# Expert weight prefetch schedule: which expert uses the side buffers, ring load order on the sync queue, and activation table warming

A Trainium2 kernel in raw Bass, reviewed for correctness before it was run.

## The reference

~~~python
import math
import jax, jax.numpy as jnp
from jax import lax
import numpy as np
D_MODEL = 1024
BATCH = 1
SEQ = 256
DEPTH = 1
DEC_BATCH = 8
DEC_SEQ = 1
PAST_LEN = 2048
PAGE_SIZE = 128
POOL_WIDTH = D_MODEL // 2
POOL_GROUPS = 4
POOL_GROUP_DIM = POOL_WIDTH // POOL_GROUPS
POOL_WINDOWS = (2, 4, 8, 16)
POOL_HIST = max(POOL_WINDOWS) - 1
MLSTM_WIDTH = D_MODEL - POOL_WIDTH
MLSTM_HEADS = 4
HEAD_DIM = MLSTM_WIDTH // MLSTM_HEADS
CHUNK = 128
MIX_WIDTH = POOL_WIDTH + MLSTM_WIDTH
IN_COLS = POOL_WIDTH + 4 * MLSTM_WIDTH + 2 * MLSTM_HEADS
N_EXPERTS = 32
TOP_K = 4
D_FF = D_MODEL
SWIGLU_ALPHA = 1.702
SWIGLU_LIMIT = 7.0
MOE_BLOCK = 128
PLE_DIM = 256
DN_ALPHA = (2 * DEPTH) ** 0.25
DN_BETA = (8 * DEPTH) ** -0.25
LN_EPS = 1e-5
F32 = jnp.float32
kernel_name = 'hybrid_pool_mlstm_moe_deepnorm_step'
def layer_norm(x, g, b):
    xf = x.astype(F32)
    mu = jnp.mean(xf, -1, keepdims=True)
    var = jnp.mean(jnp.square(xf - mu), -1, keepdims=True)
    return ((xf - mu) * lax.rsqrt(var + LN_EPS) * g.astype(F32) + b.astype(F32)).astype(x.dtype)
def head_norm(h, g):
    mu = jnp.mean(h, -1, keepdims=True)
    var = jnp.mean(jnp.square(h - mu), -1, keepdims=True)
    return (h - mu) * lax.rsqrt(var + LN_EPS) * g.reshape(MLSTM_HEADS, HEAD_DIM).astype(F32)
def pool_mix(u, hist, pos0, w_pool, pool_scale):
    B, T, _ = u.shape
    ext = jnp.concatenate([hist.astype(u.dtype), u], axis=1)
    cs = jnp.cumsum(ext.astype(F32), axis=1)
    cs = jnp.pad(cs, ((0, 0), (1, 0), (0, 0)))
    cs = cs.reshape(B, POOL_HIST + 1 + T, POOL_GROUPS, POOL_GROUP_DIM)
    pos = pos0 + jnp.arange(T, dtype=jnp.int32)
    base = POOL_HIST + 1
    means = []
    for g, w in enumerate(POOL_WINDOWS):
        s = cs[:, base:, g] - cs[:, base - w:base - w + T, g]
        cnt = jnp.minimum(pos + 1, w).astype(F32)
        means.append(s / cnt[None, :, None])
    mean = jnp.stack(means, axis=2)
    z = mean - u.reshape(B, T, POOL_GROUPS, POOL_GROUP_DIM).astype(F32)
    out = jnp.einsum('btgc,gcd->btgd', z, w_pool.astype(F32)).reshape(B, T, POOL_WIDTH)
    out = out * pool_scale.astype(F32)
    return out.astype(u.dtype), ext[:, -POOL_HIST:]
def mlstm_chunk(carry, inp):
    C, n, m = carry
    q, k, v, ig, lf = inp
    L = q.shape[2]
    F = jnp.cumsum(lf, axis=-1)
    causal = jnp.tril(jnp.ones((L, L), dtype=bool))
    logD = F[..., :, None] - F[..., None, :] + ig[..., None, :]
    logD = jnp.where(causal, logD, -jnp.inf)
    inter = m[..., None] + F
    m_t = jnp.maximum(inter, jnp.max(logD, axis=-1))
    Dw = jnp.exp(logD - m_t[..., None])
    sc = jnp.exp(inter - m_t)
    qk = jnp.einsum('bhtk,bhsk->bhts', q, k) * Dw
    num = jnp.einsum('bhts,bhsv->bhtv', qk, v) + sc[..., None] * jnp.einsum('bhvk,bhtk->bhtv', C, q)
    den = jnp.sum(qk, axis=-1) + sc * jnp.einsum('bhk,bhtk->bht', n, q)
    h = num / jnp.maximum(jnp.abs(den), jnp.exp(-m_t))[..., None]
    m_new = m_t[..., -1]
    wk = jnp.exp(ig + F[..., -1:] - F - m_new[..., None])
    decay = jnp.exp(m + F[..., -1] - m_new)
    C_new = decay[..., None, None] * C + jnp.einsum('bhsv,bhsk->bhvk', v * wk[..., None], k)
    n_new = decay[..., None] * n + jnp.einsum('bhs,bhsk->bhk', wk, k)
    return (C_new, n_new, m_new), h
def mlstm(q, k, v, ig, lf, C0, n0, m0):
    B, T, H, dh = q.shape
    L = min(CHUNK, T)
    nc = T // L
    k = k * (dh ** -0.5)
    def to_chunks(a):
        a = a.astype(F32).reshape((B, nc, L) + a.shape[2:])
        return jnp.swapaxes(jnp.moveaxis(a, 1, 0), 2, 3)
    xs = (to_chunks(q), to_chunks(k), to_chunks(v), to_chunks(ig), to_chunks(lf))
    carry0 = (C0.astype(F32), n0.astype(F32), m0.astype(F32))
    (C, n, m), hs = lax.scan(mlstm_chunk, carry0, xs)
    h = jnp.transpose(hs, (1, 0, 3, 2, 4)).reshape(B, T, H, dh)
    return h, C, n, m
def moe(xf, w_router, b_router, w1, b1, w2, b2):
    N, D = xf.shape
    logits = xf.astype(F32) @ w_router.astype(F32) + b_router.astype(F32)
    top_v, top_e = lax.top_k(logits, TOP_K)
    gates = jax.nn.softmax(top_v, axis=-1)
    A = N * TOP_K
    e_flat = top_e.reshape(A).astype(jnp.int32)
    g_flat = gates.reshape(A)
    tok = jnp.arange(A, dtype=jnp.int32) // TOP_K
    order = jnp.argsort(e_flat)
    e_sorted = e_flat[order]
    counts = jnp.bincount(e_flat, length=N_EXPERTS)
    padded = (counts + MOE_BLOCK - 1) // MOE_BLOCK * MOE_BLOCK
    start = jnp.cumsum(counts) - counts
    ends_p = jnp.cumsum(padded)
    pstart = ends_p - padded
    dest = pstart[e_sorted] + jnp.arange(A, dtype=jnp.int32) - start[e_sorted]
    n_blocks = (A + MOE_BLOCK - 1) // MOE_BLOCK + N_EXPERTS
    P = n_blocks * MOE_BLOCK
    slot_tok = jnp.zeros((P,), jnp.int32).at[dest].set(tok[order])
    slot_gate = jnp.zeros((P,), F32).at[dest].set(g_flat[order])
    block_start = jnp.arange(n_blocks, dtype=jnp.int32) * MOE_BLOCK
    block_exp = jnp.minimum(jnp.searchsorted(ends_p, block_start, side='right'), N_EXPERTS - 1)
    def run_block(args):
        e, toks, g = args
        xb = xf[toks]
        h = xb @ w1[e] + b1[e]
        glu = jnp.minimum(h[:, ::2], SWIGLU_LIMIT)
        lin = jnp.clip(h[:, 1::2], -SWIGLU_LIMIT, SWIGLU_LIMIT)
        a = glu * jax.nn.sigmoid(SWIGLU_ALPHA * glu) * (lin + 1)
        out = a @ w2[e] + b2[e]
        return out * g[:, None].astype(out.dtype)
    outs = lax.map(run_block, (block_exp, slot_tok.reshape(n_blocks, MOE_BLOCK),
                               slot_gate.reshape(n_blocks, MOE_BLOCK)))
    return jnp.zeros_like(xf).at[slot_tok].add(outs.reshape(P, D).astype(xf.dtype))
def decoder_layer(x, p, hist, C0, n0, m0, pos0, w_in, b_i, b_f, w_pool, pool_scale, mh_g, w_out,
                  ln1_g, ln1_b, w_router, b_router, w_mlp1, b_mlp1, w_mlp2, b_mlp2,
                  ln2_g, ln2_b, w_ple, w_ple_gate):
    B, T, D = x.shape
    proj = x @ w_in
    M = MLSTM_WIDTH
    cuts = [POOL_WIDTH, POOL_WIDTH + M, POOL_WIDTH + 2 * M, POOL_WIDTH + 3 * M,
            POOL_WIDTH + 4 * M, POOL_WIDTH + 4 * M + MLSTM_HEADS]
    u, q, k, v, o, gi, gf = jnp.split(proj, cuts, axis=-1)
    pool_out, hist_new = pool_mix(u, hist, pos0, w_pool, pool_scale)
    hs = (B, T, MLSTM_HEADS, HEAD_DIM)
    ig = gi.astype(F32) + b_i.astype(F32)
    lf = jax.nn.log_sigmoid(gf.astype(F32) + b_f.astype(F32))
    h, C, n, m = mlstm(q.reshape(hs), k.reshape(hs), v.reshape(hs), ig, lf, C0, n0, m0)
    h = jax.nn.sigmoid(o.astype(F32)) * head_norm(h, mh_g).reshape(B, T, M)
    mix = jnp.concatenate([pool_out, h.astype(x.dtype)], axis=-1) @ w_out
    x1 = layer_norm(DN_ALPHA * x + mix, ln1_g, ln1_b)
    ff = moe(x1.reshape(B * T, D), w_router, b_router, w_mlp1, b_mlp1, w_mlp2, b_mlp2).reshape(B, T, D)
    x2 = layer_norm(DN_ALPHA * x1 + ff, ln2_g, ln2_b)
    y = x2 + jax.nn.sigmoid(x2 @ w_ple_gate) * (p.astype(x2.dtype) @ w_ple)
    return y, hist_new, C, n, m
def setup_inputs(seed: int = 0) -> dict:
    key = jax.random.key(seed)
    ks = jax.random.split(key, 27)
    def nrm(k, shape, s):
        return s * jax.random.normal(k, shape, F32)
    H, dh = MLSTM_HEADS, HEAD_DIM
    return {
        'x_prompt': nrm(ks[0], (BATCH, SEQ, D_MODEL), 1.0),
        'x_sample': nrm(ks[1], (DEC_BATCH, DEC_SEQ, D_MODEL), 1.0),
        'state_pool': nrm(ks[2], (DEPTH, DEC_BATCH, POOL_HIST, POOL_WIDTH), 1.0),
        'state_mlstm_C': nrm(ks[3], (DEPTH, DEC_BATCH, H, dh, dh), 0.1),
        'state_mlstm_n': nrm(ks[4], (DEPTH, DEC_BATCH, H, dh), 0.1),
        'state_mlstm_m': nrm(ks[5], (DEPTH, DEC_BATCH, H), 0.5),
        'p_prompt': nrm(ks[6], (DEPTH, BATCH, SEQ, PLE_DIM), 1.0),
        'p_sample': nrm(ks[7], (DEPTH, DEC_BATCH, DEC_SEQ, PLE_DIM), 1.0),
        'w_in': nrm(ks[8], (DEPTH, D_MODEL, IN_COLS), D_MODEL ** -0.5),
        'b_i': nrm(ks[9], (DEPTH, H), 0.1),
        'b_f': jax.random.uniform(ks[10], (DEPTH, H), F32, 3.0, 6.0),
        'w_pool': nrm(ks[11], (DEPTH, POOL_GROUPS, POOL_GROUP_DIM, POOL_GROUP_DIM), POOL_GROUP_DIM ** -0.5),
        'pool_scale': 1.0 + nrm(ks[12], (DEPTH, POOL_WIDTH), 0.1),
        'mh_g': 1.0 + nrm(ks[13], (DEPTH, MLSTM_WIDTH), 0.1),
        'w_out': nrm(ks[14], (DEPTH, MIX_WIDTH, D_MODEL), DN_BETA * MIX_WIDTH ** -0.5),
        'ln1_g': 1.0 + nrm(ks[15], (DEPTH, D_MODEL), 0.1),
        'ln1_b': nrm(ks[16], (DEPTH, D_MODEL), 0.02),
        'w_router': nrm(ks[17], (DEPTH, D_MODEL, N_EXPERTS), D_MODEL ** -0.5),
        'b_router': nrm(ks[18], (DEPTH, N_EXPERTS), 0.01),
        'w_mlp1': nrm(ks[19], (DEPTH, N_EXPERTS, D_MODEL, 2 * D_FF), D_MODEL ** -0.5),
        'b_mlp1': nrm(ks[20], (DEPTH, N_EXPERTS, 2 * D_FF), 0.02),
        'w_mlp2': nrm(ks[21], (DEPTH, N_EXPERTS, D_FF, D_MODEL), DN_BETA * D_FF ** -0.5),
        'b_mlp2': nrm(ks[22], (DEPTH, N_EXPERTS, D_MODEL), 0.02),
        'ln2_g': 1.0 + nrm(ks[23], (DEPTH, D_MODEL), 0.1),
        'ln2_b': nrm(ks[24], (DEPTH, D_MODEL), 0.02),
        'w_ple': nrm(ks[25], (DEPTH, PLE_DIM, D_MODEL), DN_BETA * PLE_DIM ** -0.5),
        'w_ple_gate': nrm(ks[26], (DEPTH, D_MODEL, D_MODEL), D_MODEL ** -0.5),
    }
def reference(x_prompt, x_sample, state_pool, state_mlstm_C, state_mlstm_n, state_mlstm_m,
              p_prompt, p_sample, w_in, b_i, b_f, w_pool, pool_scale, mh_g, w_out,
              ln1_g, ln1_b, w_router, b_router, w_mlp1, b_mlp1, w_mlp2, b_mlp2,
              ln2_g, ln2_b, w_ple, w_ple_gate):
    yp, ys = x_prompt, x_sample
    pool_p, C_p, n_p, m_p = [], [], [], []
    pool_s, C_s, n_s, m_s = [], [], [], []
    for i in range(DEPTH):
        wts = (w_in[i], b_i[i], b_f[i], w_pool[i], pool_scale[i], mh_g[i], w_out[i],
               ln1_g[i], ln1_b[i], w_router[i], b_router[i], w_mlp1[i], b_mlp1[i],
               w_mlp2[i], b_mlp2[i], ln2_g[i], ln2_b[i], w_ple[i], w_ple_gate[i])
        hist0 = jnp.zeros((BATCH, POOL_HIST, POOL_WIDTH), yp.dtype)
        C0 = jnp.zeros((BATCH, MLSTM_HEADS, HEAD_DIM, HEAD_DIM), F32)
        n0 = jnp.zeros((BATCH, MLSTM_HEADS, HEAD_DIM), F32)
        m0 = jnp.zeros((BATCH, MLSTM_HEADS), F32)
        yp, hp, Cp, np_, mp = decoder_layer(yp, p_prompt[i], hist0, C0, n0, m0, 0, *wts)
        ys, hs, Cs, ns, ms = decoder_layer(ys, p_sample[i], state_pool[i], state_mlstm_C[i],
                                           state_mlstm_n[i], state_mlstm_m[i], PAST_LEN, *wts)
        pool_p.append(hp); C_p.append(Cp); n_p.append(np_); m_p.append(mp)
        pool_s.append(hs); C_s.append(Cs); n_s.append(ns); m_s.append(ms)
    new_pool_prompt = jnp.stack(pool_p)
    new_C_prompt = jnp.stack(C_p)
    new_n_prompt = jnp.stack(n_p)
    new_m_prompt = jnp.stack(m_p)
    new_pool_sample = jnp.stack(pool_s)
    new_C_sample = jnp.stack(C_s)
    new_n_sample = jnp.stack(n_s)
    new_m_sample = jnp.stack(m_s)
    return (yp, ys, new_pool_prompt, new_C_prompt, new_n_prompt, new_m_prompt,
            new_pool_sample, new_C_sample, new_n_sample, new_m_sample)
_drawn_inputs = setup_inputs
def setup_inputs(seed=0):
    import zlib
    import numpy as np
    out = dict(_drawn_inputs(seed))
    spreads = {}
    factors = {'b_router': 3.347, 'b_mlp1': 8.0, 'b_mlp2': 6.29, 'ln2_b': 2.974}
    for name, (base, spread) in spreads.items():
        noise = np.random.default_rng([zlib.crc32(name.encode()), seed]).standard_normal(out[name].shape)
        drawn = base * np.exp(spread * noise) if base else spread * noise
        out[name] = __import__('jax').numpy.asarray(drawn.astype(out[name].dtype))
    for name, factor in factors.items():
        out[name] = (out[name] * factor).astype(out[name].dtype)
    return out
~~~

## The kernel before

This version passed the check below.

Parts that the change does not touch are left out, as marked.

~~~python
from contextlib import ExitStack
import numpy as np
import concourse.bass as bass
from concourse import mybir
F32 = mybir.dt.float32
BF16 = mybir.dt.bfloat16
I32 = mybir.dt.int32
U32 = mybir.dt.uint32
ALU = mybir.AluOpType
ACT = mybir.ActivationFunctionType
AX = mybir.AxisListType
P = 128
D = 1024
KD = D // P
SEQ = 256
SAMPLES = 8
TOK = SEQ + SAMPLES
CHUNKS = [(0, P), (P, P), (SEQ, SAMPLES)]
HEADS = 4
HD = 128
WIDE = HD + 1
HIST = 15
WINDOWS = (2, 4, 8, 16)
STATES = SAMPLES * HEADS
EXPERTS = 32
TOPK = 4
FF = 1024
PLE = 256
BLOCK = 64
PASSES = -(-TOK // BLOCK)
STEP = 4
TABLE = PASSES * EXPERTS + 2 * STEP
GTABLE = TABLE + 1
FAR = 16384.0
ALPHA = 2.0 ** 0.25
EPS = 1e-5
LIMIT = 7.0
SIG = 1.702
SLOTS = 16
SLOT = 2048
UNITS = 12
FIRST = 4
SINGLES = ()
COLUMNS_IN = (0, 512, 1024, 1536, 2048)
T_U, T_Q, T_K, T_V, T_O = range(0, 20, 4)
TILES = 20
ORDER = (0, 2, 1)
C_ID, C_CAUSAL, C_BEFORE, C_ONES, C_SLOT = 0, 128, 256, 384, 512
C_EXP = C_SLOT + BLOCK
C_HIST = C_EXP + EXPERTS
C_CNT = C_HIST + 4 * SAMPLES
C_LIM = C_CNT + 4 * 16
C_BLK = C_LIM + 4
C_EPS = C_BLK + PASSES
C_SEL = C_EPS + 1
C_HEAD = C_SEL + TABLE
C_KIND = C_HEAD + STATES
C_PLACE = C_KIND + 2
C_END = C_PLACE + TABLE
# ... lines 60 to 81 left out
def build(nc, consts, x_prompt, x_sample, state_pool, state_C, state_n, state_m, p_prompt, p_sample,
# ... lines 83 to 86 left out
    with ExitStack() as ctx:
        def sb(name, shape, dt=F32):
            return ctx.enter_context(nc.sbuf_tensor(name, shape, dt))
        sems = {}
        def sem(name):
            if name not in sems:
                sems[name] = ctx.enter_context(nc.semaphore(name))
            return sems[name]
        ctx.enter_context(nc.allow_non_contiguous_dma(reason="gate columns and small states"))
        ring = sb("ring", [P, SLOTS, SLOT])
        cst = sb("cst", [P, C_END])
        xreg = sb("xreg", [P, 3 * D + 8])
        lnreg = sb("lnreg", [P, 2 * D + 8])
        late = [sb("late", [P, SLOT])[:, :], lnreg[:, 0:SLOT]]
        proj = sb("proj", [P, TILES, TOK])
        xT = sb("xT", [P, KD, TOK])
# ... lines 103 to 117 left out
        scol = sb("scol", [P, 4, STATES])
        stat = sb("stat", [P, 64])
        bank = [ctx.enter_context(nc.psum_tensor(f"bank{b}", [P, 512], F32)) for b in range(8)]
        def wide(main, at, lo, hi):
# ... lines 122 to 126 left out
        HEAD_SETS = ((0, 3), (3, 4))
        logits_bank = {0: bank[4], 2: bank[0], 1: bank[1]}
        TURNED = {0: ((bank[6], 0), (bank[7], 0)), 2: ((bank[1], 256),), 1: ((bank[6], 0), (bank[7], 0))}
        ident = cst[:, C_ID:C_ID + P]
        ones = cst[:, C_ONES:C_ONES + P]
        eps = cst[:, C_EPS:C_EPS + 1]
        xtok = xreg[:, 0:3 * D].rearrange("p (c d) -> p c d", c=3)
        ktok = xreg[:, 0:1024].rearrange("p (c h d) -> p c h d", c=2, h=HEADS)
# ... lines 135 to 138 left out
        CT = lnreg[:, 1540:2056].rearrange("p (h d) -> p h d", h=HEADS)
# ... lines 140 to 144 left out
        ROW_G, ROW_EMT, ROW_WK, ROW_SC = 0, 2, 4, 6
# ... lines 146 to 168 left out
        ncol_out = sb("ncol_out", [HEADS, HD])
        s_gate = stat[0:STATES, 0:2]
        s_col = [stat[0:STATES, 2 + i:3 + i] for i in range(14)]
        (S_M0, S_LF, S_INTER, S_M, S_NM, S_DW, S_SC, S_EMT, S_QK, S_NQ, S_DEN, S_R, S_T, S_RSTD) = range(14)
        s_bn = stat[0:STATES, 16:22]
        s_mv = stat[0:STATES, 22:24]
        h_bn = sb("h_bn", [P, HEADS, 6])
        h_mv = stat[:, 30:38].rearrange("p (h m) -> p h m", h=HEADS)
        h_rstd = stat[:, 38:42]
        ln_bn = stat[:, 42:54]
        row_bn = [ln_bn, h_bn[:, 0:2, :].rearrange("p h s -> p (h s)"), h_bn[:, 2:4, :].rearrange("p h s -> p (h s)")]
        row_mv = [stat[:, 30 + 2 * c:32 + 2 * c] for c in range(3)]
        row_rstd = [stat[:, 38 + c:39 + c] for c in range(3)]
        ln2_cols = small[:, 126:142].rearrange("p (s k) -> p s k", s=2)
        ln1_cols = small[:, 142:158].rearrange("p (s k) -> p s k", s=2)
        ln1_shift = [stat[:, 58 + c:59 + c] for c in range(3)]
        sdiag = scol[0:STATES, 3, :]
        scq = sb("scq", [P, STATES])[:, :]
# ... lines 187 to 189 left out
        SMALL_OUTS = 8
        mix2 = hist_mix[0:SAMPLES, :]
        SQ, SK, SV, SN, SCQ, SY, SPROD = range(7)
# ... lines 193 to 214 left out
        LOGIT_PARTS = {0: logit_parts[:, 0:P], 2: logit_parts[:, P:P + SAMPLES], 1: logit_parts[:, P + SAMPLES:]}
# ... lines 216 to 255 left out
        q_row = nc.dram_tensor("q_row", (STATES, HD), F32).ap()
        k_row = nc.dram_tensor("k_row", (STATES, HD), F32).ap()
        block = ctx.enter_context(nc.Block())
        K_SCALE = HD ** -0.5
# ... lines 260 to 263 left out
        def pair_weights(e, u):
# ... lines 265 to 267 left out
            return w_mlp2[0, bass.ds(e, 1), r * 4 * P:(r + 1) * 4 * P, :].rearrange("o (p a) f -> p (o a f)", a=4)
        def unit_weights(e, u):
            if u < 8:
                rows_ = w_mlp1[0, e, (u - u % 2) * P:(u - u % 2 + 2) * P, :].rearrange("(p a) f -> p a f", a=2)
# ... lines 272 to 281 left out
        LAST_BANKS = {0: (bank[7], bank[4]), 1: (bank[2], bank[3]), 2: (bank[5], bank[0])}
        P_BANK = bank[1][:, 0:2 * P]
        EMBED_BANKS = {0: (bank[1], bank[6]), 1: (bank[4], bank[7]), 2: (bank[5],)}
        GATE_BANKS = {0: (bank[5][:, :], bank[0][:, :]), 2: (bank[1][:, 0:256],),
                      1: (bank[5][:, :], bank[0][:, 0:256], bank[2][:, 0:256])}
        PIECES = {0: (slice(0, 512), slice(512, 1024)), 1: (slice(0, 512), slice(512, 768), slice(768, 1024))}
        def slot_of(body_unit):
            return (FIRST + body_unit) % SLOTS
        def landings(body_unit):
            s = slot_of(body_unit)
            return sum(slot_of(v) == s for v in range(body_unit + 1))
        before = [2 if s < 4 else 1 if s < 10 else 0 for s in range(SLOTS)]
        @block.sync
        def _(sp):
# ... lines 296 to 322 left out
            sp.dma_start(s_col[S_M0], state_m.rearrange("o b h -> (b h) o")).then_inc(sem("states_in"), 16)
            load_block(2)
            for g in range(3):
                rows_ = slice(g * EXPERTS, (g + 1) * EXPERTS)
                sp.dma_start(bsrc[rows_, 0:2 * FF], b_mlp1[0]).then_inc(sem("bias_in"), 16)
                sp.dma_start(bsrc[rows_, 2 * FF:3 * FF], b_mlp2[0]).then_inc(sem("bias_in"), 16)
            load_block(3)
            load_block(4)
            sp.dma_start(wpool[:, :, :], w_pool[0].rearrange("g c d -> c g d")).then_inc(sem("pool_in"), 16)
            sp.dma_start(pscale, pool_scale[0].rearrange("(g d) -> d g", d=P)).then_inc(sem("pool_in"), 16)
            sp.dma_start(mhg, mh_g[0].rearrange("(g d) -> d g", d=P)).then_inc(sem("pool_in"), 16)
            sp.dma_start(Cst, state_C[0].rearrange("b h v k -> v (b h) k")).then_inc(sem("cq_in"), 16)
            sp.dma_start(wrout[:, :, :], w_router[0].rearrange("(k p) e -> p k e", p=P)).then_inc(sem("wrout_in"), 16)
            sp.dma_start(brout[:, :], b_router).then_inc(sem("wrout_in"), 16)
            for i, src in enumerate((ln1_g, ln1_b)):
                sp.dma_start(ln1_cols[:, i, :], src[0].rearrange("(k p) -> p k", p=P)).then_inc(sem("wrout_in"), 16)
                sp.dma_start(ln1_rows_of_pairs[:, i, :].rearrange("p (m a) -> p m a", a=2),
                             src[0].rearrange("(m p a) -> p m a", p=P, a=2)).then_inc(sem("wrout_in"), 16)
            def load_w_out(s):
                sp.wait_ge(sem("tile_ps"), 4 * (s // 2) + 4)
                sp.dma_start(ring[:, s, :].rearrange("p (k n) -> p k n", k=2),
                             w_out[0, 256 * s:256 * s + 256, :].rearrange("(k p) n -> p k n", p=P))\
                  .then_inc(sem(f"slot{s}"), 16)
            load_w_out(0)
            load_w_out(1)
            sp.wait_ge(sem("srow_ready"), 1)
            sp.dma_start(q_row, srow[:, SQ, :]).then_inc(sem("qk_row"), 16)
            sp.wait_ge(sem("qk_row"), 16)
            sp.dma_start(qb, q_row.partition_broadcast(P)).then_inc(sem("cq_in"), 16)
            load_w_out(2)
            load_w_out(3)
            sp.wait_ge(sem("srow_ready"), 2)
            sp.dma_start(k_row, srow[:, SK, :]).then_inc(sem("qk_row"), 16)
            sp.wait_ge(sem("qk_row"), 32)
            sp.wait_ge(sem("bias_cast"), 3)
            sp.dma_start(kb, k_row.partition_broadcast(P)).then_inc(sem("kb_in"), 16)
            def load_pair(e, j, u):
                s = slot_of(UNITS * j + u)
                sp.dma_start(pair_place(s), pair_weights(e, u)).then_inc(sem(f"slot{s}"), 16)
            def load_next(n):
                load_pair(n // UNITS, n // UNITS, n % UNITS)
            def load_late(u):
                sp.dma_start(late[u], unit_weights(EXPERTS - 1, u)).then_inc(sem("late_in"), 16)
            for n in (0, 2):
                sp.wait_ge(sem("tile_ps"), 4 * (slot_of(n) // 2) + 4)
                load_next(n)
            sp.wait_ge(sem("scq_ready"), 1)
            load_next(8)
            sp.wait_ge(sem("mem_ps"), 2)
            for c in range(2):
                sp.dma_start(xtok[:, c, :], x_prompt[0, c * P:(c + 1) * P, :]).then_inc(sem("x_again"), 16)
            sp.wait_ge(sem("rest_cleared"), 1)
            sp.dma_start(xtok[0:SAMPLES, 2, :], x_sample[:, 0, :]).then_inc(sem("x_again"), 16)
            sp.wait_ge(sem("tile_ps"), 20)
            load_next(4)
            sp.wait_ge(sem("pool_ps"), 4)
            sp.wait_ge(sem("z_ready"), 4)
            sp.dma_start(ln1_row, ln1_g.partition_broadcast(P).rearrange("p o d -> p (o d)"))\
              .then_inc(sem("ln1_in"), 16)
            load_late(0)
            sp.wait_ge(sem("wsum_ps"), 1)
            sp.dma_start(early_p[:, 0, :], p_prompt[0, 0, P:2 * P, :]).then_inc(sem("p_in"), 16)
            sp.dma_start(early_p[0:SAMPLES, 1, :], p_sample[0, :, 0, :]).then_inc(sem("p_in"), 16)
            sp.wait_ge(sem("Cnew_done"), 1)
            load_next(10)
            sp.dma_start(C_sample[0].rearrange("b h v k -> v (b h) k"), Cst).then_inc(sem("C_out"), 16)
            sp.wait_ge(sem("shT_done"), 1)
            sp.dma_start(early_wple, w_ple[0].rearrange("(k p) n -> p k n", p=P)).then_inc(sem("ple_in"), 16)
            sp.wait_ge(sem("C_out"), 16)
            load_next(6)
            sp.wait_ge(sem("mix_ps"), 5)
            for n in range(12, SLOTS, 2):
                load_next(n)
            sp.wait_ge(sem("cfin_ps"), 2)
            load_late(1)
            for n in range(SLOTS, UNITS * STEP, 2):
                sp.wait_ge(sem("units_used"), n - SLOTS + 2)
                load_next(n)
            def load_body(e, done, closing=False):
                for n in range(0, UNITS * STEP, 2):
                    j, u = divmod(n, UNITS)
                    single = closing and j == STEP - 1 and u in SINGLES
                    if closing and j == STEP - 1 and u < len(late):
                        continue
                    sp.wait_ge(sem("units_used"), done + (n - SLOTS + 2))
                    if single:
                        for a in range(2):
                            s = slot_of(n + a)
                            sp.dma_start(ring[:, s, :], unit_weights(e + j, u + a)).then_inc(sem(f"slot{s}"), 16)
                    else:
                        load_pair(e + j, j, u)
            bodies = EXPERTS // STEP
            last = (bodies - 1) * STEP
            with sp.Fori(1, bodies - 1) as i:
                load_body(i * STEP, i * (STEP * UNITS))
            sp.wait_ge(sem("passes_ready"), 1)
            npass = sp.value_load(extra[0:1, 0:1], min_val=0, max_val=PASSES - 1) + 1
            with sp.If(npass > 1):
                with sp.Fori(1, npass) as b:
                    load_body(last, b * (EXPERTS * UNITS) - STEP * UNITS)
                    with sp.Fori(0, bodies - 1) as i:
                        load_body(i * STEP, b * (EXPERTS * UNITS) + i * (STEP * UNITS))
            sp.nop()
            used = npass * (EXPERTS * UNITS)
            load_body(last, used - STEP * UNITS, True)
            def wait_slot(s):
                sp.wait_ge(sem("units_used"), used + ((s - FIRST) % SLOTS + 1 - SLOTS))
            wait_slot(5)
            sp.dma_start(ring[:, 5, 0:PLE], p_prompt[0, 0, 0:P, :]).then_inc(sem("p_in"), 16)
            sp.dma_start(ring[:, 4, :].rearrange("p (k n) -> p k n", k=2),
                         w_ple[0].rearrange("(k p) n -> p k n", p=P)).then_inc(sem("ple_in"), 16)
            wait_slot(7)
            for i in range(4):
                if 6 + i == 8:
                    wait_slot(9)
                sp.dma_start(ring[:, 6 + i, :].rearrange("p (k n) -> p k n", k=2),
                             w_ple_gate[0, 256 * i:256 * i + 256, :].rearrange("(k p) n -> p k n", p=P))\
                  .then_inc(sem(f"pgate_in{i}"), 16)
            wait_slot(15)
            for i, src in enumerate((ln2_g, ln2_b)):
                sp.dma_start(ring[:, 15, D * i:D * i + D], src.partition_broadcast(P).rearrange("p o d -> p (o d)"))\
                  .then_inc(sem("ln2_in"), 16)
            for half in range(2):
                sp.wait_ge(sem("y_done"), half + 1)
                sp.dma_start(y_prompt[0, 0:P, PIECES[0][half]], final(0, P)[:, PIECES[0][half]]).then_inc(sem("y_out"), 16)
# ... lines 448 to 456 left out
        def _(pe):
# ... lines 458 to 470 left out
            def project(t):
# ... lines 472 to 475 left out
                for k in range(KD):
                    if b == 0:
                        if j % 2 == 0 and k == 0:
                            pe.wait_ge(sem(f"slot{j // 2}"), 16)
                        w = ring[:, j // 2, :].rearrange("p (k n) -> p k n", k=KD)[:, k, (j % 2) * P:(j % 2 + 1) * P]
                    else:
                        s = 2 * b + k // 4
                        if j == 0 and k % 4 == 0:
                            pe.wait_ge(sem(f"slot{s}"), 16)
                        w = ring[:, s, :].rearrange("p (k n) -> p k n", k=4)[:, k % 4, j * P:(j + 1) * P]
# ... lines 486 to 621 left out
            def mix(c, banks, ks, halves=(0, 1)):
                t0, n = CHUNKS[c]
                for half in halves:
# ... lines 625 to 628 left out
                    if ks[-1] == KD - 1:
                        last.then_inc(sem("mix_ps"), 1)
            def turn_rows(c, half, ready):
                n = CHUNKS[c][1]
# ... lines 633 to 685 left out
            for k in range(KD):
                w = ring[:, k // 2, :].rearrange("p (k n) -> p k n", k=2)
                for q in range(4):
                    last = pe.matmul(bank[3][32 * q:32 * q + SAMPLES, 0:256], mixT[:, k, SEQ:TOK],
                                     w[:, k % 2, 256 * q:256 * q + 256], start=(k == 0), stop=(k == KD - 1))
            last.then_inc(sem("mix_ps"), 1)
            pe.wait_ge(sem("pT_done"), 1)
            turn_rows(0, 0, 1)
# ... lines 694 to 757 left out
                    for h in range(2):
                        half = slice(BLOCK * h, BLOCK * (h + 1))
                        last = pe.matmul(banks[h][:, :], hotT[half, buffer, c * P:(c + 1) * P], eout[half, :],
                                         start=True, stop=True)
                else:
                    for q in range(4):
                        for h in range(2):
                            half = slice(BLOCK * h, BLOCK * (h + 1))
                            last = pe.matmul(banks[h][32 * q:32 * q + SAMPLES, 0:P], hotT[half, buffer, SEQ:TOK],
                                             eout[half, q * P:(q + 1) * P], start=True, stop=True)
                last.then_inc(sem("comb_ps"), 1)
            def turn_gathered():
                for q in range(4):
                    last = pe.transpose(bank[6][:, q * P:(q + 1) * P], xg_of_pairs[:, q // 2, q % 2, :], ident)
                last.then_inc(sem("xgT_ps"), 1)
            def landed(u, i4, closing):
                s = slot_of(u)
                if closing and u // UNITS == STEP - 1 and (u % UNITS) // 2 * 2 in SINGLES:
                    seen = landings(u) if u % 2 == 0 else 1
                    pe.wait_ge(sem(f"slot{s}"), i4 * 12 + 16 * (before[s] + seen) if u % 2 == 0 else 16 * (before[s] + 1))
                elif u % 2 == 0:
                    pe.wait_ge(sem(f"slot{s}"), i4 * 12 + 16 * (before[s] + landings(u)))
            def expert(n, j, closing=False):
                i4 = n - j
                final_one = closing and j == STEP - 1
                pe.wait_ge(sem("xgT_done"), n + 1)
                pe.wait_ge(sem("h_read"), n * 2 + 1)
                for t in range(2):
                    for q in range(2):
                        col = FF * t + 512 * q
                        pe.matmul(bank[q][BLOCK * t:BLOCK * (t + 1), :], sel[:, j % 2, 0:BLOCK],
                                  bias_parts[:, col:col + 512], start=True, stop=False)
                def product(k, rows_, q):
                    for t in range(2):
                        col = FF * t + 512 * q
                        last = pe.matmul(bank[q][BLOCK * t:BLOCK * (t + 1), :], xgT[:, k % 4, k // 4, :],
                                         rows_[:, col:col + 512], start=False, stop=(k == KD - 1))
                    return last
                for k in range(KD):
                    u = UNITS * j + k
                    s = slot_of(u)
                    rows_ = ring[:, s, :]
                    if final_one and k < len(late):
                        pe.wait_ge(sem("late_in"), 16 * len(late))
                        rows_ = late[k]
                    else:
                        landed(u, i4, closing)
                    if k == 5:
                        pe.wait_ge(sem("comb_read"), n * 3 + 3)
                    if k < KD - 2:
                        product(k, rows_, 0)
                        product(k, rows_, 1).then_inc(sem("units_used"), 1)
                    elif k == KD - 2:
                        product(k, ring[:, s, :], 0)
                    else:
                        product(k, ring[:, s, :], 0).then_inc(sem("first_half"), 1)
                        for back in (1, 0):
                            product(k - back, ring[:, s - back, :], 1).then_inc(sem("units_used"), 1)
                    if k == 1:
                        pe.wait_ge(sem("out_done"), n + 1)
                        pe.wait_ge(sem("comb_read"), n * 3 + 1)
                        combine(0, (j + 1) % 2)
                    elif k == 3:
                        pe.wait_ge(sem("comb_read"), n * 3 + 2)
                        combine(1, (j + 1) % 2)
                    elif k == 5:
                        combine(2, (j + 1) % 2)
                if not final_one:
                    if j == 0:
                        pe.wait_ge(sem("sample_moved"), 11)
                    pe.wait_ge(sem("onehot_ready"), n * 3 + 5)
                    gather(n + 1)
                    pe.wait_ge(sem("hotT_done"), n + 1)
                    spread_places((j + 1) % 2)
                if final_one:
                    for _ in range(2):
                        pe.matmul(bank[2][:, 0:384], ident, xtok[:, 0, 0:384], start=True, stop=True)
                for m in range(4):
                    if m == 0:
                        pe.wait_ge(sem("act_ready"), n * 2 + 2)
                    last = pe.transpose(bank[3][:, m * P:(m + 1) * P], act_out[:, m * P:(m + 1) * P], ident)
                last.then_inc(sem("aT_ps"), 1)
                if not final_one:
                    pe.wait_ge(sem("xg_copied"), n + 2)
                    turn_gathered()
# ... lines 843 to 847 left out
                for k in range(8):
                    u = UNITS * j + 8 + k // 2
                    s = slot_of(u)
                    if k % 2 == 0:
                        landed(u, i4, closing)
                    w = ring[:, s, :].rearrange("p (a f) -> p a f", a=2)
                    t, m = k // 4, k % 4
# ... lines 855 to 872 left out
            npass = pe.value_load(extra[0:1, 0:1], min_val=0, max_val=PASSES - 1) + 1
            with pe.Fori(0, npass * EXPERTS - STEP, STEP) as n:
                for j in range(STEP):
                    expert(n + j, j)
            for j in range(STEP):
                expert(npass * EXPERTS - STEP + j, j, True)
            pe.wait_ge(sem("p_in"), 48)
            pe.wait_ge(sem("h_read"), npass * (2 * EXPERTS) + 1)
# ... lines 881 to 887 left out
            pe.wait_ge(sem("hotT_done"), npass * EXPERTS)
            combine(0, (STEP - 1) % 2, LAST_BANKS[0])
            combine(2, (STEP - 1) % 2, LAST_BANKS[2])
            pe.wait_ge(sem("xg_copied"), npass * EXPERTS)
            combine(1, (STEP - 1) % 2, LAST_BANKS[1])
            pT = ring[:, 5, 768:768 + 2 * P].rearrange("p (k n) -> p k n", k=2)
            wple_sb = ring[:, 4, :].rearrange("p (k n) -> p k n", k=2)
# ... lines 895 to 913 left out
            def gate_piece(c, i, before):
                t0, n = CHUNKS[c]
                for k in range(KD):
                    if i == 0:
                        pe.wait_ge(sem("x2T_done"), before + k + 1)
                    if c == 0 and i == 0 and k % 2 == 0:
                        pe.wait_ge(sem(f"pgate_in{k // 2}"), 16)
                    last = pe.matmul(GATE_BANKS[c][i], x2T[:, k, t0:t0 + n], gate_weights(k)[:, PIECES[c][i]],
# ... lines 922 to 945 left out
        def _(dve):
# ... lines 947 to 951 left out
            TT = dve.tensor_tensor
            TS = dve.tensor_scalar
            STT = dve.scalar_tensor_tensor
# ... lines 955 to 1188 left out
            def route(i):
# ... lines 1190 to 1198 left out
                step(TT(oh4[0:n], cst[0:n, C_EXP:C_EXP + EXPERTS].unsqueeze(1).to_broadcast([n, TOPK, EXPERTS]),
                        idx4[0:n, :].unsqueeze(2).to_broadcast([n, TOPK, EXPERTS]), ALU.is_equal))
                with nc.allow_low_precision(reason="a sum of zeros and at most one one"):
                    step(dve.tensor_reduce(mask[0:n, c, :], oh4[0:n].rearrange("p k e -> p e k"), AX.X, ALU.add),
                         "mask_ready")
# ... lines 1204 to 1216 left out
            for half in range(2):
                dve.wait_ge(sem("mix_ps"), half + 1)
                residual(0, half, bank[half])
            moments(0, "row_mv")
# ... lines 1221 to 1227 left out
            moments(2, "row_mv")
            dve.wait_ge(sem("mix_ps"), 4)
            residual(1, 0, bank[2])
            route(0)
# ... lines 1232 to 1234 left out
            peak_of(1)
            dve.wait_ge(sem("mix_ps"), 5)
            residual(1, 1, bank[5])
            moments(1, "row_mv")
# ... lines 1239 to 1269 left out
            def accumulate(c, n, ins_bank):
# ... lines 1271 to 1280 left out
                ins.then_inc(sem("comb_read"), 1)
            def expert(n, j, final_one=False):
                for c in range(2):
                    dve.wait_ge(sem("comb_ps"), n * 3 + 1 + c)
# ... lines 1285 to 1287 left out
                if j == 0:
                    dve.wait_ge(sem("sample_moved"), 9)
                if not final_one:
                    one_hot(n + 1, (j + 1) % 2)
                dve.wait_ge(sem("comb_ps"), n * 3 + 3)
                accumulate(2, n, (bank[7], bank[4]))
                for q in range(2):
# ... lines 1295 to 1305 left out
                    TT(act_out.rearrange("p (a q x) -> p q x a", a=4, q=2)[:, q], lin[:, q, :].rearrange("p (x a) -> p x a", a=4),
                       sig[:, q, :].rearrange("p (x a) -> p x a", a=4), ALU.mult).then_inc(sem("act_ready"), 1)
                if not final_one:
                    hot_turned(n + 1, (j + 1) % 2)
                    turned(n + 1)
# ... lines 1311 to 1347 left out
            dve.wait_ge(sem("gates_table"), 1)
            with dve.Fori(0, npass * EXPERTS - STEP, STEP) as n:
                for j in range(STEP):
                    expert(n + j, j)
            for j in range(STEP):
                expert(npass * EXPERTS - STEP + j, j, j == STEP - 1)
            done = npass * (3 * EXPERTS)
            def last_sum(c):
# ... lines 1356 to 1409 left out
        def _(act):
# ... lines 1411 to 1417 left out
            def empty_tile(t):
                act.wait_ge(sem("tile_ps"), t + 1)
                if t >= 16:
                    ins = act.activation(proj[:, t, :], bank[t % 2][:, 0:TOK], ACT.Sigmoid)
                elif T_K <= t < T_V:
                    ins = act.activation(proj[:, t, :], bank[t % 2][:, 0:TOK], ACT.Copy, scale=K_SCALE)
# ... lines 1424 to 1478 left out
            def root(out_, in_, name):
                act.activation(out_, in_, ACT.Sqrt, bias=eps[0:in_.shape[0], :]).then_inc(sem(name), 1)
            empty_tile(13)
            pool_group(0)
# ... lines 1483 to 1539 left out
            ln1_root(0, 0)
            act.wait_ge(sem("mix_ps"), 3)
            for q in range(4):
                act.copy(mix2[:, 256 * q:256 * q + 256], bank[3][32 * q:32 * q + SAMPLES, 0:256])\
                   .then_inc(sem("mix2_done"), 1)
            turned_rows(0, 0, 1)
            turned_rows(0, 1, 2)
            ln1_rows(0, 0, 2)
            parts_out(0)
            ln1_root(1, 2)
            turned_rows(2, 0, 3)
            parts_out(1)
            ln1_rows(1, 2, 3)
            turned_rows(1, 0, 4)
            turned_rows(1, 1, 5)
            ln1_root(2, 1)
            parts_out(2)
            ln1_rows(2, 1, 5)
            act.wait_ge(sem("ple_ps"), 1)
            act.copy(embedded_samples, EMBED_BANKS[2][0][:, 0:256]).then_inc(sem("ple_done"), 1)
            act.wait_ge(sem("sum_cleared"), 1)
            for half in range(2):
                act.dma_start(eout[BLOCK * half:BLOCK * half + 1, :], ln1_b[0:1, 512 * half:512 * half + 512])\
                   .then_inc(sem("ln1_in"), 16)
            def embedded_early(half):
                act.wait_ge(sem("ple_ps"), half + 2)
                act.copy(embedded_rows[:, 512 * half:512 * half + 512], EMBED_BANKS[1][half][:, :]).then_inc(sem("ple_done"), 1)
            embedded_early(0)
            for i in range(3):
                top_exp(i)
            def expert(n, j, final_one=False):
                for q in range(2):
                    act.wait_ge(sem("halves_ready"), n * 4 + 2 * q + 1)
                    act.activation(sig[:, q, :], glu[:, q, :], ACT.Sigmoid, scale=SIG).then_inc(sem("sig_ready"), 1)
                if not final_one:
                    act.wait_ge(sem("gathered"), n + 2)
                    act.copy(hist_mix[:, 0:512], bank[2][:, :]).then_inc(sem("xg_copied"), 1)
                act.wait_ge(sem("aT_ps"), n + 1)
                act.copy(aT, bank[3][:, :].rearrange("p (m s) -> p m s", m=4)).then_inc(sem("aT_done"), 1)
                act.wait_ge(sem("units_used"), n * UNITS + UNITS)
                act.copy(eout, bank[4][:, :]).then_inc(sem("out_done"), 1)
            act.wait_ge(sem("gathered"), 1)
            act.copy(hist_mix[:, 0:512], bank[2][:, :]).then_inc(sem("xg_copied"), 1)
            embedded_early(1)
            act.wait_ge(sem("ple_done"), 3)
            act.nop().then_inc(sem("out_done"), 1)
            act.wait_ge(sem("gates_table"), 2)
            for q in range(1, 4):
                act.copy(gate_table[32 * q:32 * q + SAMPLES, 2, :], gate_table[0:SAMPLES, 2, :])\
                   .then_inc(sem("sample_moved"), 1)
            act.wait_ge(sem("sample_begun"), 1)
            for q in range(4):
                act.copy(sample_sum[32 * q:32 * q + SAMPLES, :].rearrange("b (h j) -> b h j", h=2),
                         sample_row.rearrange("b (h q j) -> b q h j", h=2, q=4)[:, q])\
                   .then_inc(sem("sample_moved"), 1)
            act.wait_ge(sem("ple_ps"), 3)
            act.copy(part_high, xtok[0:SAMPLES, 2, :]).then_inc(sem("part_cast"), 1)
            for q in range(1, 3):
                act.copy(pos_table[32 * q:32 * q + SAMPLES, 2, :], pos_table[0:SAMPLES, 2, :])\
                   .then_inc(sem("sample_moved"), 1)
            act.wait_ge(sem("part_rest"), 1)
            act.copy(part_mid, xtok[0:SAMPLES, 2, :]).then_inc(sem("part_cast"), 1)
            act.wait_ge(sem("part_cast"), 2)
            act.copy(sample_parts[32:32 + SAMPLES, :], part_mid).then_inc(sem("sample_moved"), 1)
            act.wait_ge(sem("part_rest"), 2)
            act.copy(sample_parts[0:SAMPLES, :], part_high).then_inc(sem("sample_moved"), 1)
            act.wait_ge(sem("sample_moved"), 11)
            act.wait_ge(sem("passes_ready"), 1)
            npass = act.value_load(extra[0:1, 0:1], min_val=0, max_val=PASSES - 1) + 1
            with act.Fori(0, npass * EXPERTS - STEP, STEP) as n:
                for j in range(STEP):
                    expert(n + j, j)
            for j in range(STEP):
                expert(npass * EXPERTS - STEP + j, j, j == STEP - 1)
            pT = ring[:, 5, 768:768 + 2 * P].rearrange("p (k n) -> p k n", k=2)
            act.wait_ge(sem("pT_ps"), 2)
            act.copy(pT, P_BANK.rearrange("p (k t) -> p k t", k=2)).then_inc(sem("pT_done"), 1)
            warm = stat[:, 57:58]
            act.activation(warm, eps, ACT.Sqrt)
            def last_root(i, c):
                n = CHUNKS[c][1]
                act.wait_ge(sem("row_mv"), i + 4)
                root(row_rstd[c][0:n, :], row_mv[c][0:n, 1:2], "row_rstd")
            def turned_x2(i, c, ks):
                t0, n = CHUNKS[c]
                for k in ks:
                    if k % 4 == 0:
                        act.wait_ge(sem("x2T_ps"), 2 * i + k // 4 + 1)
                    act.activation(x2T[:, k, t0:t0 + n], (bank[7], bank[4])[k // 4][:, (k % 4) * P:(k % 4) * P + n],
                                   ACT.Identity, bias=ln2_cols[:, 1, k:k + 1], scale=ln2_cols[:, 0, k:k + 1])\
                       .then_inc(sem("x2T_done"), 1)
            def embedded():
                for half in range(2):
                    act.wait_ge(sem("ple_ps"), 4 + half)
                    act.copy(ring[:, 0, 512 * half:512 * half + 512], EMBED_BANKS[0][half][:, :]).then_inc(sem("ple_done"), 1)
            def opened(c, i, count):
                act.wait_ge(sem("gate_ps"), count)
                act.activation(gate_out(c)[:, PIECES[c][i]], GATE_BANKS[c][i], ACT.Sigmoid).then_inc(sem("sig_done"), 1)
            last_root(0, 0)
            act.wait_ge(sem("ln2_cols_in"), 32)
            turned_x2(0, 0, range(4))
            last_root(1, 1)
            turned_x2(0, 0, range(4, KD))
            embedded()
            act.wait_ge(sem("comb_read"), npass * (3 * EXPERTS) + 3)
            for q in range(4):
                act.copy(sample_row.rearrange("b (h q j) -> b q h j", h=2, q=4)[:, q],
                         sample_sum[32 * q:32 * q + SAMPLES, :].rearrange("b (h j) -> b h j", h=2))\
                   .then_inc(sem("sample_moved"), 1)
            last_root(2, 2)
            turned_x2(1, 1, range(KD))
            opened(0, 0, 1)
            opened(0, 1, 2)
            turned_x2(2, 2, range(KD))
            for q in range(4):
                act.copy(ring[0:SAMPLES, 2, 256 * q:256 * q + 256], embedded_samples[32 * q:32 * q + SAMPLES, :])\
                   .then_inc(sem("ple_done"), 1)
            act.wait_ge(sem("gate_ps"), 3)
            for q in range(4):
                act.activation(gate_out(2)[0:SAMPLES, 256 * q:256 * q + 256],
                               GATE_BANKS[2][0][32 * q:32 * q + SAMPLES, :], ACT.Sigmoid).then_inc(sem("sig_done"), 1)
            for i in range(3):
                opened(1, i, 4 + i)
# ... lines 1663 to 1749 left out
INPUTS = ["x_prompt", "x_sample", "state_pool", "state_mlstm_C", "state_mlstm_n", "state_mlstm_m", "p_prompt",
          "p_sample", "w_in", "b_i", "b_f", "w_pool", "pool_scale", "mh_g", "w_out", "ln1_g", "ln1_b", "w_router",
          "b_router", "w_mlp1", "b_mlp1", "w_mlp2", "b_mlp2", "ln2_g", "ln2_b", "w_ple", "w_ple_gate"]
OUTPUTS = [(1, SEQ, D), (SAMPLES, 1, D), (1, 1, HIST, 4 * P), (1, 1, HEADS, HD, HD), (1, 1, HEADS, HD), (1, 1, HEADS),
           (1, SAMPLES, HIST, 4 * P), (1, SAMPLES, HEADS, HD, HD), (1, SAMPLES, HEADS, HD), (1, SAMPLES, HEADS)]
def kernel(**inputs):
# ... lines 1756 to 1761 left out
    args = [nc.dram_tensor(name, a.shape, mybir.dt.from_np(a.dtype), kind="ExternalInput").ap()
            for name, a in arrays.items()]
    args += [nc.dram_tensor(f"out_{i}", shape, F32, kind="ExternalOutput").ap() for i, shape in enumerate(OUTPUTS)]
    build(nc, *args)
    r = run_bass_kernel_spmd(nc, [arrays], core_ids=[0])
    return tuple(r.results[0][f"out_{i}"] for i in range(len(OUTPUTS)))
~~~

## The change

The change moves the two side buffers `late` from the last expert to the first expert of the closing body, expert `EXPERTS - STEP`. The first two weight units of that body are then already in SBUF when it begins, and the sync queue can go straight on to the units after them. The load of units 12 and 13 is issued once the third mix result exists, ahead of the wait on `C_out`. A dummy Sigmoid brings in its activation table before the expert loop starts.

~~~diff
--- before.py
+++ after.py
@@ -361,9 +361,9 @@
                 sp.dma_start(pair_place(s), pair_weights(e, u)).then_inc(sem(f"slot{s}"), 16)
             def load_next(n):
                 load_pair(n // UNITS, n // UNITS, n % UNITS)
             def load_late(u):
-                sp.dma_start(late[u], unit_weights(EXPERTS - 1, u)).then_inc(sem("late_in"), 16)
+                sp.dma_start(late[u], unit_weights(EXPERTS - STEP, u)).then_inc(sem("late_in"), 16)
             for n in (0, 2):
                 sp.wait_ge(sem("tile_ps"), 4 * (slot_of(n) // 2) + 4)
                 load_next(n)
             sp.wait_ge(sem("scq_ready"), 1)
@@ -387,13 +387,14 @@
             load_next(10)
             sp.dma_start(C_sample[0].rearrange("b h v k -> v (b h) k"), Cst).then_inc(sem("C_out"), 16)
             sp.wait_ge(sem("shT_done"), 1)
             sp.dma_start(early_wple, w_ple[0].rearrange("(k p) n -> p k n", p=P)).then_inc(sem("ple_in"), 16)
+            sp.wait_ge(sem("mix_ps"), 3)
+            load_next(12)
             sp.wait_ge(sem("C_out"), 16)
             load_next(6)
             sp.wait_ge(sem("mix_ps"), 5)
-            for n in range(12, SLOTS, 2):
-                load_next(n)
+            load_next(14)
             sp.wait_ge(sem("cfin_ps"), 2)
             load_late(1)
             for n in range(SLOTS, UNITS * STEP, 2):
                 sp.wait_ge(sem("units_used"), n - SLOTS + 2)
@@ -401,9 +402,9 @@
             def load_body(e, done, closing=False):
                 for n in range(0, UNITS * STEP, 2):
                     j, u = divmod(n, UNITS)
                     single = closing and j == STEP - 1 and u in SINGLES
-                    if closing and j == STEP - 1 and u < len(late):
+                    if closing and j == 0 and u < len(late):
                         continue
                     sp.wait_ge(sem("units_used"), done + (n - SLOTS + 2))
                     if single:
                         for a in range(2):
@@ -796,9 +797,9 @@
                 for k in range(KD):
                     u = UNITS * j + k
                     s = slot_of(u)
                     rows_ = ring[:, s, :]
-                    if final_one and k < len(late):
+                    if closing and j == 0 and k < len(late):
                         pe.wait_ge(sem("late_in"), 16 * len(late))
                         rows_ = late[k]
                     else:
                         landed(u, i4, closing)
@@ -1579,8 +1580,10 @@
                 act.wait_ge(sem("units_used"), n * UNITS + UNITS)
                 act.copy(eout, bank[4][:, :]).then_inc(sem("out_done"), 1)
             act.wait_ge(sem("gathered"), 1)
             act.copy(hist_mix[:, 0:512], bank[2][:, :]).then_inc(sem("xg_copied"), 1)
+            warm = stat[:, 57:58]
+            act.activation(warm, eps, ACT.Sigmoid)
             embedded_early(1)
             act.wait_ge(sem("ple_done"), 3)
             act.nop().then_inc(sem("out_done"), 1)
             act.wait_ge(sem("gates_table"), 2)
@@ -1613,9 +1616,8 @@
                 expert(npass * EXPERTS - STEP + j, j, j == STEP - 1)
             pT = ring[:, 5, 768:768 + 2 * P].rearrange("p (k n) -> p k n", k=2)
             act.wait_ge(sem("pT_ps"), 2)
             act.copy(pT, P_BANK.rearrange("p (k t) -> p k t", k=2)).then_inc(sem("pT_done"), 1)
-            warm = stat[:, 57:58]
             act.activation(warm, eps, ACT.Sqrt)
             def last_root(i, c):
                 n = CHUNKS[c][1]
                 act.wait_ge(sem("row_mv"), i + 4)
~~~

## The check

The check is the build for the chip, then a run in the instruction-level simulator with its race detector on. The run must end, and the outputs must be finite and agree with the reference within bounds. The ways it can end:

A. it passes
B. a data race: two accesses to the same memory (SBUF, PSUM or DRAM) that nothing orders, a PSUM bank conflict among them
C. a semaphore race: a wait that different increments can meet, or an increment or clear that is not ordered with a wait and can change what the wait sees
D. deadlock or hang: instructions wait on each other for ever, whether the build finds the cycle, the simulator stops, or the run times out
E. NaN or inf turns up in an output or on the way
F. wrong values: finite, but they differ from the reference by more than the check allows
G. a read of memory that was never written or still holds another tile's data, or an access out of bounds
H. the build refuses the kernel: no space, an operand or instruction that the hardware rules do not allow, or a check of the builder such as low-precision accumulation
I. the chip stops the program with an error

## The review, before the run

**Ring counts in the closing body (least trusted).** `load_pair` adds 16 to the even slot's semaphore. PE waits in `landed` for `i4 * 12 + 16 * (before[s] + landings(u))`. `landings(u)` counts every body unit up to `u` that maps to the slot, on the assumption that each was loaded through the ring.

The old skip was n = 36, with `slot_of(36)` = 40 % 16 = 8. Slot 8 serves units 4, 20 and 36, so the skipped load was its last, and no later `landed` wait counted it.

The new skip is n = 0, with `slot_of(0)` = 4. Slot 4 serves units 0, 16 and 32, so the skipped load is its first. Neither `landings` nor `landed` changes, and `SINGLES` is empty, so its special branch is dead.

With npass = 1:
- Before the closing body, slot 4 has `before[4]` = 1 load plus 7 bodies of 3 loads, which makes 22 × 16 = 352.
- Closing j = 0, k = 0 and 1 read `late[k]` and never wait on slot 4. Both still increment `units_used`.
- SP skips n = 0 and loads n = 2 to 14. It loads n = 16 once `units_used` reaches done + 2, so slot 4 reaches 368.
- Closing j = 1, k = 4 is u = 16. PE waits for 28 × 12 + 16 × (1 + 2) = 384.
- The only remaining increment of slot 4 is load n = 32, which SP gates on `units_used >= done + (n - SLOTS + 2)` = done + 18.
- PE has finished units 0 to 15, so `units_used` stands at done + 16. Units 16 and 17 cannot be consumed.

With done = 336, PE waits for slot4 ≥ 384 while it holds 368. SP waits for `units_used` ≥ 354 while it holds 352. Neither can move.

For general npass, the supply is 384·npass − 16 against a wait of 384·npass. The shortage of one load does not depend on routing. ACT then stalls on `aT_ps` for that expert, and DVE stalls on `first_half` or later work.

**Side buffers.** `late[0]` and `late[1]` now hold expert 28's units 0 and 1. They are filled before the body loop, and PE waits for `late_in` 32. PE uses them at closing j = 0, which is expert 28 in the final pass. Producer and consumer agree. Non-closing bodies still load n = 0 normally.

**Earlier `load_next(12)`.** It writes slots 0 and 1, which held `w_out` rows for k = 0 to 3. The sample mix reads all k and then raises `mix_ps` to 3, so that reader has finished. Chunk 1's product over k = 0 to 3 must also precede that increment on PE. The `ks` argument of `mix` and the separate banks 2 and 5 suggest an early lower half, but those calls are not shown. This is the main alternative: a DMA write racing a PE read. Slots 2 and 3 still wait for `mix_ps` 5.

**New SP wait.** `mix_ps` ≥ 3 now comes before `load_next(6)`. Those units are first needed in expert 0, after the mix, so no cycle forms there.

**Warm Sigmoid.** It writes `stat[:, 57:58]`, which lies between `ln_bn` (ends at 54) and `ln1_shift` (starts at 58). `eps` was already used by earlier roots. The later Sqrt rewrites the same column on the same in-order queue, after many semaphore waits. Nothing shown reads it.

**Ring reuse at the end.** `wait_slot` counts `units_used`, and the totals per body are unchanged. The tail would be sound if it were reached.

**Shapes and numerics.** `unit_weights` receives a Python integer in both versions, and the layouts are unchanged. No build refusal, NaN or wrong value is visible before the stall.

Chances: A 3%, B 5%, C 1%, D 88%, E 0.5%, F 1%, G 0.5%, H 0.5%, I 0.5%.

Forecast: D

## The result

The version deadlocked.

~~~text
DeadlockException: Deadlock detected!
simulate(): machine quiescent with 22 timeline(s) still parked — deadlock:
  core 0 I-2093: parked on DeviceAcquire { device: Engine { engine: PE, component: WAIT_STAGE }, role: OTHER, parts: DeviceParts { mask: 65535, mode: 0 } }
  core 0 I-2093: parked on SemWait { wait: SyncWait { sync_type: semaphore, id: 112, ant_name: Some("slot4"), wait_mode: sem_ge_reg, wait_value: None, wait_reg: Some("PE_tmp_2059") }, receive_overhead_ns: 29 }
  core 0 I-2094: parked on DeviceAcquire { device: Engine { engine: PE, component: WAIT_STAGE }, role: OTHER, parts: DeviceParts { mask: 65535, mode: 0 } }
  core 0 I-2095: parked on DeviceAcquire { device: Engine { engine: PE, component: WAIT_STAGE }, role: OTHER, parts: DeviceParts { mask: 65535, mode: 0 } }
  core 0 I-2096: parked on DeviceAcquire { device: Engine { engine: PE, component: WAIT_STAGE }, role: OTHER, parts: DeviceParts { mask: 65535, mode: 0 } }
  core 0 I-2098: parked on DeviceAcquire { device: Engine { engine: PE, component: WAIT_STAGE }, role: OTHER, parts: DeviceParts { mask: 65535, mode: 0 } }
  core 0 I-4341: parked on SemWait { wait: SyncWait { sync_type: semaphore, id: 250, ant_name: Some("halves_ready"), wait_mode: sem_ge_reg, wait_value: None, wait_reg: Some("Activation_tmp_4338") }, receive_overhead_ns: 8 }
  core 0 I-4343: parked on DeviceAcquire { device: Engine { engine: Activation, component: WAIT_STAGE }, role: OTHER, parts: DeviceParts { mask: 65535, mode: 0 } }
  core 0 I-4675: parked on SemWait { wait: SyncWait { sync_type: semaphore, id: 96, ant_name: Some("barrier_Pool_Activation_PE_DVE_SP_gather"), wait_mode: sem_ge_imm, wait_value: Some(4), wait_reg: None }, receive_overhead_ns: 8 }
  core 0 I-4817: parked on SemWait { wait: SyncWait { sync_type: semaphore, id: 214, ant_name: Some("comb_ps"), wait_mode: sem_ge_reg, wait_value: None, wait_reg: Some("DVE_tmp_3651") }, receive_overhead_ns: 11 }
  core 0 I-774: parked on SemWait { wait: SyncWait { sync_type: semaphore, id: 146, ant_name: Some("units_used"), wait_mode: sem_ge_reg, wait_value: None, wait_reg: Some("SP_tmp_771") }, receive_overhead_ns: 0 }
  Core 0: SP waits for PE, PE waits for SP.
  The program has branches, so an instruction said to be still to come may never run.
  Core 0: SP is stuck at I-774 (DMACopy, kernel.py:361): units_used (Sem146) is 352 and must be >= 354. PE I-2096 (Matmult, kernel.py:794) would add 1, but comes 3 instructions after I-2093, where PE is stuck; 31 more instructions would add to it.
[cut]
~~~

## The repair

A later version passed the same check. Against the failing version:

~~~diff
--- before.py
+++ after.py
@@ -771,19 +771,20 @@
                 for q in range(4):
                     last = pe.transpose(bank[6][:, q * P:(q + 1) * P], xg_of_pairs[:, q // 2, q % 2, :], ident)
                 last.then_inc(sem("xgT_ps"), 1)
             def landed(u, i4, closing):
                 s = slot_of(u)
                 if closing and u // UNITS == STEP - 1 and (u % UNITS) // 2 * 2 in SINGLES:
                     seen = landings(u) if u % 2 == 0 else 1
                     pe.wait_ge(sem(f"slot{s}"), i4 * 12 + 16 * (before[s] + seen) if u % 2 == 0 else 16 * (before[s] + 1))
                 elif u % 2 == 0:
-                    pe.wait_ge(sem(f"slot{s}"), i4 * 12 + 16 * (before[s] + landings(u)))
+                    missing = 1 if closing and s == slot_of(0) else 0
+                    pe.wait_ge(sem(f"slot{s}"), i4 * 12 + 16 * (before[s] + landings(u) - missing))
             def expert(n, j, closing=False):
                 i4 = n - j
                 final_one = closing and j == STEP - 1
                 pe.wait_ge(sem("xgT_done"), n + 1)
                 pe.wait_ge(sem("h_read"), n * 2 + 1)
                 for t in range(2):
                     for q in range(2):
                         col = FF * t + 512 * q
                         pe.matmul(bank[q][BLOCK * t:BLOCK * (t + 1), :], sel[:, j % 2, 0:BLOCK],
~~~

## Why

The fault is a cumulative count that kept a load which the change removed. In `load_body`, `if closing and j == 0 and u < len(late): continue` now skips n = 0 of the closing body. `slot_of(0)` is 4, and ring slot 4 also serves units 16 and 32. PE still waited in `landed` for `i4 * 12 + 16 * (before[s] + landings(u))`, and `landings(16)` counts v = 0 and v = 16, so it is 2.

The old skip was n = 36. Its slot is 8, shared with units 4 and 20. It was that slot's last load of expert weights, and PE read `late` in its place, so no later wait counted it. Moving the skip to the slot's first load of the closing body made every later wait on `slot4` one load too high.

**The numbers.** The tool reports `units_used` at 352 with 354 required. Seven full bodies give 7 × 48 = 336, and closing units 0 to 15 give 16 more. This fits npass = 1.

- Supply to slot 4: `before[4]` is 1, seven bodies bring 3 loads each, and closing n = 16 brings one. That is 23 × 16 = 368.
- Demand at u = 16, which is closing j = 1, k = 4: 28 × 12 + 16 × (1 + 2) = 384.

**The order in each engine.**

- PE: the wait on `slot4` at I-2093 comes before the matmul I-2096 that would raise `units_used`. Unit 16 issues four matmuls, two column halves by two values of t, and the increment is on the fourth. This agrees with the tool's "3 instructions after I-2093". The "31 more instructions" besides I-2096 agree with the 32 units left out of 48.
- SP: load n = 16 comes first and was issued. Later in the loop, n = 32 waits for `units_used` ≥ 336 + 32 − 16 + 2 = 354, and only then issues its `load_pair`, which is I-774. That load is the only remaining increment of slot 4.

So PE waits for SP's load n = 32, and SP waits for PE to consume units 16 and 17. DVE on `comb_ps` is downstream, and ACT on `halves_ready` most likely is. PE has not reached `combine(2, ...)` at k = 5, which DVE's third `comb_ps` wait needs, and ACT's first wait in the expert is on `halves_ready`, whose increments stand in lines left out.

**The repair.** `missing = 1 if closing and s == slot_of(0) else 0` and the `- missing` in the wait bring demand back to supply: 368 at u = 16 and 384 at u = 32. This is a cure and not a weakening. Slot 4 holds 352 before load 16 and 368 only after it, so each wait still proves that its own load landed. In the closing body, unit 0 takes the `late` branch and does not call `landed`. Odd units do not wait, since a pair load signals the even slot alone.

The repair's diff touches nothing else. The earlier `load_next(12)`, the added `mix_ps` wait, the warming Sigmoid and the new `late` contents therefore stayed in the version that passed, and none of them had to change for the stall to go.

**Not settled.** The failing run fits npass = 1. In general the supply is 384·npass − 16 against a demand of 384·npass, so the shortage does not depend on npass. No run shown is identified as having more than one pass. The tool's list is also cut.

## On a chip

It would do harm on a chip too: the kernel would hang, since the two waits in the code cannot both be met whatever the timing. This rests on the code's counts and on the Trainium skill's page "Debugging Trainium Hangs", which names unsatisfiable semaphore waits as a cause of hangs; no chip run is shown.

## The review in hindsight

The review was right, and the deciding step was to ask what position the skipped load holds within its slot: "The new skip is n = 0, with `slot_of(0)` = 4. Slot 4 serves units 0, 16 and 32, so the skipped load is its first." From there it counted 368 against 384 and named SP's wait as 354 against 352. The tool printed 354 and 352; the part of its message shown does not give the two slot counts.

One side remark was wrong: "ACT then stalls on `aT_ps` for that expert, and DVE stalls on `first_half` or later work." ACT was parked on `halves_ready` and DVE on `comb_ps`. The printed code pointed to this. ACT's `expert` waits on `halves_ready` before `aT_ps`. DVE's `expert` waits for `n * 3 + 3` on `comb_ps`, which PE raises only after k = 5, past its stall at k = 4. The remark did not affect the forecast.

The early `load_next(12)`, which the review kept open as a possible race against chunk 1's product, was left in the repaired version, which passed the check.

## What to carry to other kernels

When a semaphore is cumulative and waits use a computed total, removing or moving one producer can make every later wait on that semaphore ask for the wrong count. Work out which load of its buffer is skipped: dropping the last one can be harmless, while dropping an earlier one leaves every later threshold that still counts it too high. Then compare supply with demand at the next use, and check whether the load that would fill the gap is itself gated on the stalled consumer.
